# A change to a kernel

A Trainium2 kernel in Tile for eight cores. Each change is traced through the code before it is run; then its result is given, and at the end why.

## The inputs

From the reference program:

~~~python
D_MODEL = 1024
BATCH = 1
SEQ = 256
DEPTH = 2
CHUNK = 64
HEAD_DIM = 64
EPS = 1e-6
ATTN_HEADS = 8
ATTN_WIDTH = ATTN_HEADS * HEAD_DIM
LEFT_CHUNKS = 8
BAND_CHUNKS = LEFT_CHUNKS + 1
BAND_LEN = BAND_CHUNKS * CHUNK
MAX_REL = 128
REL_TABLE = MAX_REL + CHUNK
SSM_WIDTH = D_MODEL // 4
SSM_GROUP = 16
SSM_GROUPS = SSM_WIDTH // SSM_GROUP
SSM_STATE = 64
DT_MIN = 1e-3
DT_MAX = 1e-1
RET_HEADS = 4
RET_WIDTH = RET_HEADS * HEAD_DIM
ROPE_BASE = 10000.0
MIX_WIDTH = ATTN_WIDTH + SSM_WIDTH + RET_WIDTH
IN_WIDTH = 3 * ATTN_WIDTH + SSM_WIDTH + 4 * RET_WIDTH
N_GROUPS = 4
EXPERTS_PER_GROUP = 8
N_EXPERTS = N_GROUPS * EXPERTS_PER_GROUP
TOP_K = 2
EXPERT_FF = 256
kernel_name = "hybrid_streaming_encoder_hmoe"
~~~

The reference program's inputs, by name, type and shape, before any split over the cores:

~~~text
x: bfloat16 [1, 256, 1024]
c: bfloat16 [1, 1024]
norm1_g: bfloat16 [2, 1024]
norm2_g: bfloat16 [2, 1024]
w_ada: bfloat16 [2, 1024, 6144]
b_ada: bfloat16 [2, 6144]
w_in: bfloat16 [2, 1024, 2816]
attn_rel_bias: bfloat16 [2, 8, 192]
ssm_a_re: bfloat16 [2, 16, 64]
ssm_a_im: bfloat16 [2, 16, 64]
ssm_log_dt: bfloat16 [2, 16]
ssm_b_re: bfloat16 [2, 16, 64, 16]
ssm_b_im: bfloat16 [2, 16, 64, 16]
ssm_c_re: bfloat16 [2, 16, 16, 64]
ssm_c_im: bfloat16 [2, 16, 16, 64]
ssm_d: bfloat16 [2, 256]
ssm_w_glu: bfloat16 [2, 256, 256]
ssm_b_glu: bfloat16 [2, 256]
ret_gn_g: bfloat16 [2, 256]
w_out: bfloat16 [2, 1024, 1024]
moe_w_group: bfloat16 [2, 1024, 4]
moe_b_group: bfloat16 [2, 4]
moe_w_expert: bfloat16 [2, 1024, 32]
moe_b_expert: bfloat16 [2, 32]
moe_w_gate: bfloat16 [2, 32, 1024, 256]
moe_w_up: bfloat16 [2, 32, 1024, 256]
moe_w_down: bfloat16 [2, 32, 256, 1024]
final_g: bfloat16 [1024]
~~~

## The kernel

This version passes the check below. Parts that the changes do not touch are left out, as marked.

~~~python
import math
import numpy as np
import ml_dtypes
import concourse.bass as bass
from concourse import mybir
BF = mybir.dt.bfloat16
F32 = mybir.dt.float32
I32 = mybir.dt.int32
E = mybir.EngineType
A = mybir.ActivationFunctionType
O = mybir.AluOpType
X = mybir.AxisListType.X
RG = [list(range(8))]
CORES = ("core_a", "core_b", "hbm")
EPS = 1e-6
# ... lines 16 to 21 stand in the diff
        "c": (None, CORES),
        "w_ada": (None, CORES, None),
# ... lines 24 to 37 left out
def _tables():
    bf = ml_dtypes.bfloat16
    ident = np.eye(128, dtype=np.float32)
# ... lines 41 to 58 left out
    trow = np.broadcast_to(np.arange(256, dtype=np.float32), (128, 256))
# ... lines 60 to 62 left out
    cst = np.concatenate([ident, ones, trow, perm, ct, st, anti, mask, tri, full, slot], 1).astype(bf)
# ... lines 64 to 75 left out
def kernel(tc, ins, outs):
# ... lines 77 to 84 left out
    V, S, G, PE, SP = nc.vector, nc.scalar, nc.gpsimd, nc.tensor, nc.sync
    sync = mybir.DependencyInfo(mybir.DependencyClass.Sync, mybir.DependencyReason.DATA)
    def tt(o, a, b, op, e=None):
        return (e or V).tensor_tensor(out=o, in0=a, in1=b, op=op)
    def ts(o, a, s1, op0, s2=None, op1=None, e=None):
        kw = {} if op1 is None else dict(op1=op1)
        return (e or V).tensor_scalar(out=o, in0=a, scalar1=s1, scalar2=s2, op0=op0, **kw)
    def stt(o, a, s, b, op0, op1):
        return V.scalar_tensor_tensor(out=o, in0=a, scalar=s, in1=b, op0=op0, op1=op1)
# ... lines 94 to 98 left out
    ):
        def ps(dt=F32, name="ps"):
            return pm.tile([128, 512 if dt == F32 else 1024], dt, name=name, tag="ps")
        modp = [kp.tile([128, 8, n], F32, name=f"modp{i}") for i, n in enumerate((16, 32, 48))]
# ... lines 103 to 107 left out
        cwk = [kp.tile([128, 2, 4], BF, name=f"cwk{l}") for l in range(2)]
        mrv = [[kp.tile([128, 8, 64], BF, name=f"mrv{l}{j}") for j in range(4)] for l in range(2)]
        hT1 = [[kp.tile([128, 4, 256], BF, name=f"hT1_{l}{j}") for j in range(2)] for l in range(2)]
        fin = [kp.tile([128, 2, 512], BF, name=f"fin{j}") for j in range(2)]
        shared = [t[:] for t in modp + yta + yts + ytr + sum(h2k, []) + msk + cwk + sum(mrv, []) + hT1[0] + hT1[1] + fin]
        with tc.collective(replica_groups=RG, shared_outs=shared, sems=len(shared)) as cc:
            nsem = [0]
            def xchg(dst, src, **kw):
                sem = cc.sems[nsem[0]]
                nsem[0] += 1
                inc = cc.remote_dma_broadcast_einops(dst, src, remote_sem=sem, **kw)
                cc.wait_inc(sem, inc, acquire=[dst])
            paced = []
            WINDOW = 3
            def pload(o, i):
                d = SP.dma_start(out=o, in_=i)
                if len(paced) >= WINDOW:
                    tc.add_manual_dep(d.ins, paced[-WINDOW].ins.name, sync, reason="pace")
                paced.append(d)
                return d
            wada = kp.tile([128, 6144], BF, name="wada", tag="wada")
# ... lines 129 to 133 left out
            cst = kp.tile([128, 2304], BF, name="cst")
# ... lines 135 to 141 left out
            rb = kp.tile([2, 192], BF, name="rb")
            bgl = kp.tile([1, 2, 256], BF, name="bgl")
            bglu = kp.tile([1, 2, 256], BF, name="bglu")
            epst = kp.tile([128, 1], F32, name="epst")
            G.memset(epst[:], EPS)
            nhalf = kp.tile([128, 2], F32, name="nhalf")
            G.memset(nhalf[:], -0.5)
            onesrow = kp.tile([1, 32], BF, name="onesrow")
# ... lines 150 to 155 left out
            are = kp.tile([128, 2], BF, name="are")
            aim = kp.tile([128, 2], BF, name="aim")
            ldt = kp.tile([128, 2], BF, name="ldt")
            G.dma_start(out=are[:], in_=ins["ssm_a_re"][:, :, :].rearrange("l g p -> (g p) l"))
            for g in range(2):
                G.dma_start(out=ldt[g * 64:(g + 1) * 64, :],
                            in_=bass.AP(ins["ssm_log_dt"][:, :].tensor, g, [[0, 64], [2, 2]]))
            G.dma_start(out=aim[:], in_=ins["ssm_a_im"][:, :, :].rearrange("l g p -> (g p) l"))
            ident, ones = cst[:, 0:128], cst[:, 128:256]
            trow, perm = cst[:, 256:512], cst[:, 512:640]
# ... lines 166 to 188 stand in the diff
            dd = kp.tile([32, 2], BF, name="dd")
            dec = kp.tile([128, 384], BF, name="dec")
            gng = kp.tile([128, 2, 32], BF, name="gng")
            gnh = kp.tile([128, 2, 32], F32, name="gnh")
            def setup_loads():
                for j, nm in enumerate(("re", "im")):
                    G.dma_start(out=br[:, :, j, :], in_=ins["ssm_b_" + nm][:, :, :, :].rearrange("l g p c -> (g p) l c"))
                for j, nm in enumerate(("re", "im")):
                    for g in range(2):
                        G.dma_start(out=cb[g * 16:(g + 1) * 16, :, j, g * 64:(g + 1) * 64],
                                    in_=ins["ssm_c_" + nm][:, g].rearrange("l c p -> c l p"))
                G.dma_start(out=dd[:], in_=ins["ssm_d"][:, :].rearrange("l p -> p l"))
                G.dma_start(out=gng[:], in_=bass.AP(ins["ret_gn_g"][:, :].tensor, 0, [[0, 128], [32, 2], [1, 32]]))
                G.tensor_scalar(out=bglu[:], in0=bgl[:], scalar1=0.5, scalar2=None, op0=O.mult)
                G.tensor_scalar(out=gnh[:], in0=gng[:], scalar1=0.5, scalar2=None, op0=O.mult)
            dmy = kp.tile([128, 4], F32, name="dmy")
            mod = kp.tile([128, 96], F32, name="mod")
            bada = kp.tile([128, 96], F32, name="bada")
            gvec = kp.tile([128, 40], F32, name="gvec")
# ... lines 208 to 210 left out
            def mod_send(i, w, c0, n):
                p = ps(name="pmod")
                for j in range(n):
# ... lines 214 to 221 stand in the diff
            def make_scale(l, which):
# ... lines 223 to 232 stand in the diff
                if pre is not None:
                    pre()
                for j in range(2):
                    S.activation(out=sq[:, 4 * j:4 * j + 4], in_=xT[:, 4 * j:4 * j + 4], func=A.Square)
# ... lines 237 to 243 stand in the diff
                xs = wk.tile([128, 8, 32], F32, name="nxs")
                for j in range(2):
                    q = slice(4 * j, 4 * j + 4)
# ... lines 247 to 270 stand in the diff
                    if l == 0:
                        mod_recv(0, 0, 16)
                    else:
                        mod_recv(2, 48, 48)
                    return make_scale(l, 0)
                h1b = [kp.tile([128, 4, 32], BF, name=f"h1b{l}{j}") for j in range(2)]
                last = norm(xT, ss, [t[:] for t in h1b], nwarm=(26 if l == 0 else 16), reload=reload)
# ... lines 278 to 304 stand in the diff
                G.tensor_copy(s3[:, 256:512], s2[:, 0:256])
                cosT.append(c2)
                ssA.append(s2)
                ssB.append(s3)
            def ssm_weights(l):
# ... lines 310 to 333 left out
            def attn_bias(l):
                p = ps()
                PE.matmul(p[:, 0:256], lhsT=anti, rhs=hk[:, l, 128:384], start=True, stop=True)
                PE.matmul(p[:, 256:512], lhsT=anti, rhs=hk[:, l, 0:256], start=True, stop=True)
                b = kp.tile([128, 512], BF, name=f"bias{l}")
                tt(b[:], p[:], mask, O.add)
                return b
            th = kp.tile([128, 1], F32, name="cth")
            S.activation(out=th[:], in_=ccol[:], func=A.Tanh, scale=0.5)
            cf = kp.tile([128, 1], F32, name="cf")
            ts(cf[:], ccol[:], 0.5, O.mult)
            stt(cond[:], th[:], 1.0, cf[:], O.add, O.mult)
# ... lines 346 to 382 stand in the diff
            SP.dma_start(out=scr[:, :], in_=rbx[:])
# ... lines 384 to 393 stand in the diff
            t1_, t2_, t3_ = small("t1_"), small("t2_"), small("t3_")
            tt(wr[:], nr[:], lamr[:], O.mult)
            tt(t1_[:], ni[:], lami[:], O.mult)
            tt(t2_[:], ni[:], lamr[:], O.mult)
            tt(t3_[:], nr[:], lami[:], O.mult)
            tt(wr[:], wr[:], t1_[:], O.add)
# ... lines 400 to 403 left out
            ssmw, bias = [], []
# ... lines 405 to 416 left out
            def load_mid(l):
                wo = kp.tile([128, 8, 1024], BF, name="wo", tag="wo")
                wg = kp.tile([128, 2, 256], BF, name="wglu", tag="wglu")
                for h in range(4):
                    pload(wo[:, h, :], ins["w_out"][l, 0:512].rearrange("(q h) f -> q h f", h=4)[:, h, :])
                for h in range(2):
                    pload(wo[:, 6 + h, :], ins["w_out"][l, 768:1024].rearrange("(q h) f -> q h f", h=2)[:, h, :])
                pload(wg[:], ins["ssm_w_glu"][l].rearrange("(q h) f -> q h f", h=2))
# ... lines 425 to 431 stand in the diff
                    d_ = kp.tile([128, 2, 1024], BF, name="md", tag=f"md{e}")
# ... lines 433 to 439 stand in the diff
                    ws.append((gu, d_))
                return ws
            load_wada(0, 2048, 4096)
            mid = load_mid(0)
            load_router()
            moew = load_moe(0)
# ... lines 446 to 451 stand in the diff
                for k0 in (0, 4):
                    for p_, n, c in ((prq, 128, 128), (pu, 32, 416), (pqk, 128, 0)):
# ... lines 454 to 456 left out
                S.copy(out=rq[:], in_=prq[:, 0:256])
                u_ = wk.tile([32, 256], BF, name="u_")
                S.copy(out=u_[:], in_=pu[0:32, 0:256])
                psw = ps(name="psw")
                PE.matmul(psw[:, 0:256], lhsT=perm, rhs=rq[:], start=True, stop=True)
                q_ = wk.tile([64, 256], BF, name="q_")
                k_ = wk.tile([64, 256], BF, name="k_")
                S.activation(out=q_[:], in_=pqk[0:64, 0:256], func=A.Copy, scale=0.125)
# ... lines 465 to 472 stand in the diff
                    for i in range(2):
                        for k in range(8):
                            PE.matmul(ptm[:, i * 256:i * 256 + 160], lhsT=rhs(k)[:, i * 128:(i + 1) * 128],
                                      rhs=w[:, k, 256:416], start=(k == 0), stop=(k == 7))
# ... lines 477 to 482 stand in the diff
                PE.matmul(pb[:, 256:512], lhsT=bT[:, 128:256], rhs=u_[:], start=True, stop=True)
                qr = wk.tile([64, 256], BF, name="qr")
                kr = wk.tile([64, 256], BF, name="kr")
                tt(qr[:], r0[0:64, :], r1[0:64, :], O.add)
                tt(kr[:], r0[64:128, :], r1[64:128, :], O.add)
                if l == 0:
                    bias.append(attn_bias(0))
                b_ = wk.tile([128, 512], BF, name="b_", tag="b_")
# ... lines 491 to 501 left out
                z0 = wk.tile([128, 512], BF, name="z0", tag="z0")
                z1 = wk.tile([128, 512], BF, name="z1", tag="z1")
                z = wk.tile([128, 512], BF, name="z", tag="z")
                x0 = wk.tile([128, 512], BF, name="x0", tag="x0")
                x1 = wk.tile([128, 512], BF, name="x1", tag="x1")
                def scan(j):
                    c = slice(j * 256, (j + 1) * 256)
                    tt(z0[:, c], z0[:, c], z1[:, c], O.add)
                    V.tensor_tensor_scan(out=z[:, c], data0=rr[:, l:l + 1].to_broadcast([128, 256]),
# ... lines 511 to 528 stand in the diff
                PE.matmul(pyr[:, 0:64], lhsT=inn[:, 0:128], rhs=vv[:, 0, 64:128], start=True, stop=True)
# ... lines 530 to 553 stand in the diff
                py = ps(name="py")
                PE.matmul(py[0:32, 0:256], lhsT=dg[:], rhs=u_[:], start=True, stop=False)
                PE.matmul(py[0:32, 0:256], lhsT=cT[:, 2, :], rhs=x1[:, 0:256], start=False, stop=False)
                PE.matmul(py[0:32, 0:256], lhsT=cT[:, 0, :], rhs=x0[:, 0:256], start=False, stop=False)
                PE.matmul(py[0:32, 0:256], lhsT=cT[:, 2, :], rhs=x0[:, 256:512], start=False, stop=False)
                PE.matmul(py[0:32, 0:256], lhsT=cT[:, 1, :], rhs=x1[:, 256:512], start=False, stop=True)
# ... lines 560 to 576 left out
                stt(s1_[:], s0[:], 1.0, py[0:32, 0:256], O.add, O.mult)
                yrT = wk.tile([32, 256], BF, name="yrT")
                V.tensor_copy(yrT[:], pyt[0:32, 0:256])
                send(2, yrT)
                ya = wk.tile([64, 256], BF, name="ya")
                S.copy(out=ya[:], in_=pya[0:64, 0:256])
# ... lines 583 to 598 stand in the diff
                first = [True]
                def oproj(h, r_, last=False):
                    for m in range(8):
# ... lines 602 to 618 stand in the diff
                stt(ys2[:], sg[:].rearrange("p (a b) -> p a b", a=2), 1.0, ys[:], O.add, O.mult)
                S.activation(out=dmy[0:1, 0:1], in_=sg[0:1, 0:1], func=A.Sqrt, scale=0.0)
                for h in range(2):
# ... lines 622 to 646 stand in the diff
                gm = wk.tile([32, 8], F32, name="gm")
                V.reduce_max(out=gm[:, 0:1], in_=pr[0:32, 0:4], axis=X)
                mk = wk.tile([32, 4], F32, name="mk")
                ts(mk[:], pr[0:32, 0:4], gm[:, 0:1], O.is_ge, -1.0, O.add)
                em = wk.tile([32, 4, 8], F32, name="em")
                stt(em[:], mk[:].unsqueeze(2).to_broadcast([32, 4, 8]), 1e30,
                    pr[0:32, 4:36].rearrange("p (g e) -> p g e", g=4), O.mult, O.add)
                em2 = em[:].rearrange("p g e -> p (g e)")
                m8 = wk.tile([32, 8], F32, name="m8")
                V.max(out=m8[:], in_=em2)
# ... lines 657 to 667 stand in the diff
                mk8 = msk[l][:].rearrange("p h e -> p (h e)")
                pp = ps(name="pp")
# ... lines 670 to 675 left out
                oh = wk.tile([128, 2, 4, CAP], BF, name="oh")
# ... lines 677 to 696 stand in the diff
                        for k in range(2 * j, 2 * j + 2):
# ... lines 698 to 701 left out
                hc = [wk.tile([128, 2, 256], BF, name=f"hc{j}", tag=("b_", "z0", "z1", "z")[j]) for j in range(4)]
                for j in range(4):
                    o, i_ = hc[j][:].rearrange("p a b -> p (a b)"), pgt[j][:]
                    if j % 2 == 0:
# ... lines 706 to 716 stand in the diff
                        tt(woh[:, h], oh[:, h], cwk[l][:, h, :].unsqueeze(2).to_broadcast([128, 4, CAP]), O.mult, e=G)
                    pot = ps(BF, name="pot")
                    for a in range(2):
                        for h in range(2):
                            PE.transpose(pot[:, (a * 2 + h) * 128:(a * 2 + h + 1) * 128],
                                         woh[:, h, 2 * a:2 * a + 2, :].rearrange("p e c -> p (e c)"), ident)
                    for a in range(2):
                        S.copy(out=ohT[:, a, :].rearrange("p (s h q) -> p h s q", s=8, h=2),
                               in_=pot[:, a * 256:(a + 1) * 256].rearrange("p (h s q) -> p h s q", h=2, s=8))
                def gate_up(e):
                    gu = moew[e][0]
# ... lines 728 to 741 left out
                def down(a, pair, py2):
                    for n in range(2):
                        for ft in range(2):
                            for i in range(2):
                                PE.matmul(py2[n][i * CAP:(i + 1) * CAP, :], lhsT=pair[i][:, ft, :],
# ... lines 747 to 753 stand in the diff
                def scatter(y_, a, acc):
                    for m in range(8):
                        PE.matmul(acc[m // 2][:, (m % 2) * 256:(m % 2 + 1) * 256],
                                  lhsT=y_[m // 4][:, (m % 4) * 128:(m % 4 + 1) * 128], rhs=ohT[:, a, :],
                                  start=(a == 0 and m % 2 == 0), stop=(a == 1 and m % 2 == 1))
                hTf = kp.tile([128, 8, 2, 128], BF, name="hTf")
                def overflow(es, acc):
# ... lines 761 to 771 left out
                    for e in es:
                        gu, d_ = moew[e]
                        aT = wk.tile([128, 2, 8, 2, 16], BF, name="aT")
                        for h in range(2):
# ... lines 776 to 785 left out
                            for ft in range(2):
                                PE.transpose(pz[:, ft * 128:(ft + 1) * 128], o1[:, ft * 128:(ft + 1) * 128], ident)
                            V.tensor_copy(aT[:, :, :, h, :], pz[:, 0:256].rearrange("p (f s q) -> p f s q", f=2, s=8))
                        for ft in range(2):
                            for m in range(8):
                                PE.matmul(acc[m // 2][:, (m % 2) * 256:(m % 2 + 1) * 256],
                                          lhsT=d_[:, ft, m * 128:(m + 1) * 128],
# ... lines 793 to 802 stand in the diff
                acc = [ps(name=f"acc{j}") for j in range(4)]
                scatter(y0, 0, acc)
# ... lines 805 to 832 stand in the diff
                        for r in range(8):
                            PE.matmul(pz[:, i * 64:(i + 1) * 64], lhsT=ident, rhs=mrv[l][2 * j + i][:, r, :],
                                      start=(i == 0 and r == 0), stop=(i == 1 and r == 7))
# ... lines 836 to 844 stand in the diff
                    PE.transpose(p[0:32, k * 128:(k + 1) * 128], yb[:, 4 * j + k, :], ident)
                yo = kp.tile([32, 512], BF, name=f"yo{j}")
                if j == 0:
                    V.tensor_copy(yo[:], p[0:32, 0:512])
                else:
                    S.copy(out=yo[:], in_=p[0:32, 0:512])
                xchg(fin[j][:], yo[:], repeat="R (p h) f -> S (R p) h f", sizes=dict(p=16))
                SP.dma_start(out=out[0].rearrange("(q h) f -> q h f", h=2)[:, :, 512 * j:512 * j + 512], in_=fin[j][:])
~~~

## The check

Each version is built for the chip and then run in the instruction-level simulator with its race detector on. The run must end, and the outputs must be finite and agree with the reference within bounds. A version can fail by a data race, a semaphore race, a deadlock, NaN or inf, wrong values, a read of memory that it has not written, or a refusal by the build. The simulator fills memory that was never written with NaN and refuses most reads of bytes that still belong to an earlier tile. Tile gives a tile its slot at its first write; tiles of one tag take their slots in the order in which the code first writes them, while other ready work may be reordered; a deadlock over slots is found when the kernel is built. The race detector takes semaphore waits and drains, with what follows from them, as order. Queue order serves between TensorE's matmuls and transposes, except in the row-tile case below; on another engine it does not order a compute instruction's write after an earlier compute instruction's read, whatever the distance. It also counts as data races, when nothing orders them, two engines on one PSUM bank and 32-partition quadrant, reads included; two matmuls from different row tiles of one tiling mode into one bank and quadrant; and two Pool instructions in which different Q7 cores both read or both write the same 16 partitions, the cores being counted from each operand's start partition. A wait on an engine's compute instruction covers its earlier compute instructions. Most reads of SBUF or PSUM bytes last written under another tensor's name are refused, padding included.

## Change 1, to the kernel above

~~~diff
--- before.py
+++ after.py
@@ -16,6 +16,7 @@
 MAGIC = 12582912.0
 C1 = 6.28125
 C2 = 2.0 * math.pi - C1
+TWO_PI = 6.2831845
 CAP = 64
 def input_shard_spec():
     return {
@@ -166,23 +167,25 @@
             ct, st = cst[:, 640:896], cst[:, 896:1152]
             anti, mask = cst[:, 1152:1280], cst[:, 1280:1792]
             tri, full, slot = cst[:, 1792:1920], cst[:, 1920:2048], cst[:, 2048:2304]
-            def load_win(l, ld):
-                w = kp.tile([128, 8, 448], BF, name="win", tag="win")
+            win = [kp.tile([128, 8, 448], BF, name="win", tag="win")]
+            def load_win(l, ld, part=range(9)):
+                w = win[l]
                 src = ins["w_in"][l].rearrange("(k p) f -> p k f", p=128)
                 hp = pid // 2
                 own = hp * 64 + (pid % 2) * 32
                 oth = hp * 64 + (1 - pid % 2) * 32
-                for c0, n, off in (
+                cols = (
                     (128, 64, hp * 64 + 1792), (192, 64, hp * 64 + 2048), (416, 32, pid * 32 + 1536),
                     (0, 64, pid * 64), (64, 64, pid * 64 + 512),
                     (256, 64, pid * 64 + 1024), (320, 32, own + 2304), (352, 32, oth + 2304),
                     (384, 32, own + 2560),
-                ):
+                )
+                for i in part:
+                    c0, n, off = cols[i]
                     ld(w[:, :, c0:c0 + n], src[:, :, bass.ds(off, n)])
-                return w
-            win = load_win(0, lambda o, i: SP.dma_start(out=o, in_=i))
+            plain = lambda o, i: SP.dma_start(out=o, in_=i)
+            load_win(0, plain, range(3))
             SP.dma_start(out=rb[:], in_=ins["attn_rel_bias"][:, :, :].rearrange("l h n -> (l h) n"))
-            SP.dma_start(out=bgl[:], in_=ins["ssm_b_glu"][:, :].unsqueeze(0))
             rbx = kp.tile([2, 512], BF, name="rbx")
             hk = kp.tile([128, 2, 384], BF, name="hk")
             br = kp.tile([128, 2, 2, 16], BF, name="br")
@@ -214,8 +217,11 @@
                     PE.matmul(p[:, j:j + 1], lhsT=w[:, (c0 % 48 + j) * 128:(c0 % 48 + j + 1) * 128],
                               rhs=cond[:], start=True, stop=True)
                 m = kp.tile([128, n], F32, name=f"mods{i}")
-                V.tensor_copy(m[:], p[:, 0:n])
-                xchg(modp[i][:], m[:], repeat="R p f -> S p R f")
+                def go():
+                    last = V.tensor_copy(m[:], p[:, 0:n])
+                    xchg(modp[i][:], m[:], repeat="R p f -> S p R f")
+                    return last
+                return go
             def mod_recv(i, c0, n):
                 V.tensor_reduce(out=mod[:, c0:c0 + n], in_=modp[i][:].rearrange("p r j -> p j r"), axis=X, op=O.add)
                 tt(mod[:, c0:c0 + n], mod[:, c0:c0 + n], bada[:, c0:c0 + n], O.add)
@@ -223,10 +229,10 @@
                 sc = mod[:, l * 48 + which * 24 + 8: l * 48 + which * 24 + 16]
                 stt(scal[:, l * 2 + which, :], sc, 1.0, gvec[:, which * 16 + l * 8: which * 16 + l * 8 + 8], O.add, O.mult)
                 return scal[:, l * 2 + which, :], mod[:, l * 48 + which * 24: l * 48 + which * 24 + 8]
-            def warm(n, rhs):
+            def warm(n):
                 pw = ps(name="pw")
                 for i in range(n):
-                    PE.matmul(pw[:, 0:256], lhsT=ident, rhs=rhs, start=(i == 0), stop=(i == n - 1))
+                    PE.matmul(pw[:, 0:256], lhsT=ident, rhs=cst[:, 0:256], start=(i == 0), stop=(i == n - 1))
             def norm(xT, scale_shift, outs_bf, out_f=None, nwarm=0, pre=None, reload=A.Exp):
                 sq = wk.tile([128, 8, 32], BF, name="nsq")
                 p = ps(name="pn")
@@ -237,7 +243,7 @@
                     for k in range(4 * j, 4 * j + 4):
                         PE.matmul(p[:, 0:32], lhsT=ones, rhs=sq[:, k, :], start=(k == 0), stop=(k == 7))
                 if nwarm:
-                    warm(nwarm, sq[:].rearrange("p k t -> p (k t)"))
+                    warm(nwarm)
                 m = wk.tile([128, 32], F32, name="nms")
                 S.activation(out=m[:], in_=p[:, 0:32], func=A.Sqrt, bias=epst[:])
                 s, sh = scale_shift()
@@ -247,24 +253,28 @@
                     tt(xs[:, q], xT[:, q], s[:, q].unsqueeze(2).to_broadcast([128, 4, 32]), O.mult)
                 r = wk.tile([128, 32], F32, name="nrs")
                 V.reciprocal(out=r[:], in_=m[:])
-                S.activation(out=dmy[0:1, 1:2], in_=m[0:1, 0:1], func=reload, scale=0.0)
-                last = None
-                for j in range(2):
-                    q = slice(4 * j, 4 * j + 4)
-                    rb_ = r[:].unsqueeze(1).to_broadcast([128, 4, 32])
-                    if sh is None:
-                        tt(outs_bf[j], xs[:, q], rb_, O.mult)
-                        continue
-                    xr = wk.tile([128, 4, 32], F32, name=f"nxr{j}")
-                    shb = sh[:, q].unsqueeze(2).to_broadcast([128, 4, 32])
-                    tt(xr[:], xs[:, q], rb_, O.mult)
-                    if out_f is None:
-                        last = tt(outs_bf[j], xr[:], shb, O.add)
-                    else:
-                        hf = wk.tile([128, 4, 32], F32, name=f"nhf{j}")
-                        tt(hf[:], xr[:], shb, O.add)
-                        V.tensor_copy(outs_bf[j], hf[:])
-                        tt(out_f[:, q], hf[:], outs_bf[j], O.subtract, e=(G if j == 0 else V))
+                if reload is not None:
+                    S.activation(out=dmy[0:1, 1:2], in_=m[0:1, 0:1], func=reload, scale=0.0)
+                rb_ = r[:].unsqueeze(1).to_broadcast([128, 4, 32])
+                qs = [slice(4 * j, 4 * j + 4) for j in range(2)]
+                if sh is None:
+                    for j in range(2):
+                        tt(outs_bf[j], xs[:, qs[j]], rb_, O.mult)
+                    return None
+                xr = [wk.tile([128, 4, 32], F32, name=f"nxr{j}") for j in range(2)]
+                shb = [sh[:, q].unsqueeze(2).to_broadcast([128, 4, 32]) for q in qs]
+                for j in range(2):
+                    tt(xr[j][:], xs[:, qs[j]], rb_, O.mult)
+                if out_f is None:
+                    for j in range(2):
+                        last = tt(outs_bf[j], xr[j][:], shb[j], O.add)
+                    return last
+                for j in range(2):
+                    tt(xr[j][:], xr[j][:], shb[j], O.add)
+                for j in range(2):
+                    last = V.tensor_copy(outs_bf[j], xr[j][:])
+                for j in range(2):
+                    tt(out_f[:, qs[j]], xr[j][:], outs_bf[j], O.subtract, e=(G if j == 0 else V))
                 return last
             def send_h1(l, xT, reload=A.Exp):
                 def ss():
@@ -278,27 +288,30 @@
                 for j in range(2):
                     xchg(hT1[l][j][:], h1b[j][:], repeat="R p k t -> S p k (R t)")
                 return last
-            def sincos(outs_, phase, n):
-                for o, shift in outs_:
-                    f = wk.tile([128, 256], F32, name="scf", tag="scf", bufs=2)
-                    k_ = wk.tile([128, 256], F32, name="sck", tag="sck", bufs=2)
-                    if shift:
-                        ts(f[:, 0:n], phase, shift, O.add)
-                        src = f[:, 0:n]
-                    else:
-                        src = phase
-                    ts(k_[:, 0:n], src, MAGIC, O.add, MAGIC, O.subtract)
-                    tt(f[:, 0:n], src, k_[:, 0:n], O.subtract)
-                    ts(f[:, 0:n], f[:, 0:n], 0.4999999, O.min, -0.4999999, O.max)
-                    S.activation(out=o, in_=f[:, 0:n], func=A.Sin, scale=2 * math.pi)
             cosT, ssA, ssB = [], [], []
-            def ssm_tables(l):
-                ph = wk.tile([128, 256], F32, name="ph", tag="ph")
-                ts(ph[:], trow, fr[:, l:l + 1], O.mult)
+            def ssm_tables(l, extra=()):
                 c2 = kp.tile([128, 512], BF, name=f"cosT{l}")
                 s2 = kp.tile([128, 512], BF, name=f"sinA{l}")
                 s3 = kp.tile([128, 512], BF, name=f"sinB{l}")
-                sincos([(c2[:, 0:256], 0.25), (s2[:, 0:256], 0.0)], ph[:], 256)
+                jobs = [(o, s_, None) for o, s_ in extra] + [(c2[:, 0:256], 0.25, l), (s2[:, 0:256], 0.0, l)]
+                fs, ks = [], []
+                for i, (o, s_, l_) in enumerate(jobs):
+                    n = 2 if l_ is None else 256
+                    f = wk.tile([128, n], F32, name=f"scf{n}{i % 2}", tag=f"scf{n}{i % 2}")
+                    if l_ is None:
+                        ts(f[:], fr[:], s_, O.add)
+                    else:
+                        ts(f[:], trow, fr[:, l:l + 1], O.mult, s_, O.add)
+                    fs.append(f)
+                for i, (o, s_, l_) in enumerate(jobs):
+                    n = 2 if l_ is None else 256
+                    k_ = wk.tile([128, n], F32, name=f"sck{n}{i % 2}", tag=f"sck{n}{i % 2}")
+                    ts(k_[:], fs[i][:], MAGIC, O.add, MAGIC, O.subtract)
+                    ks.append(k_)
+                for f, k_ in zip(fs, ks):
+                    tt(f[:], f[:], k_[:], O.subtract)
+                for f, (o, s_, l_) in zip(fs, jobs):
+                    S.activation(out=o, in_=f[:], func=A.Sin, scale=TWO_PI)
                 G.tensor_copy(c2[:, 256:512], c2[:, 0:256])
                 ts(s2[:, 256:512], s2[:, 0:256], -1.0, O.mult, e=G)
                 G.tensor_copy(s3[:, 0:256], s2[:, 0:256])
@@ -346,37 +359,37 @@
             lamr, lami, dt = small("lamr"), small("lami"), small("dt")
             nr, ni, den, wr, wi, t0 = (small(n) for n in ("nr", "ni", "den", "wr", "wi", "t0"))
             ar, ai, rr, kk, fr = (small(n) for n in ("ar", "ai", "rr", "kk", "fr"))
+            go = mod_send(0, wada, 0, 16)
+            S.activation(out=dt[:], in_=ldt[:], func=A.Exp)
             V.tensor_copy(lamr[:], are[:])
-            V.tensor_copy(lami[:], aim[:])
-            S.activation(out=dt[:], in_=ldt[:], func=A.Exp)
-            mod_send(0, wada, 0, 16)
-            setup_loads()
-            tt(den[:], lamr[:], lamr[:], O.mult)
-            tt(t0[:], lami[:], lami[:], O.mult)
             tt(ar[:], lamr[:], dt[:], O.mult)
-            tt(ai[:], lami[:], dt[:], O.mult)
             S.activation(out=rr[:], in_=ar[:], func=A.Exp)
             S.activation(out=dmy[0:1, 0:1], in_=rr[0:1, 0:1], func=A.Sqrt, scale=0.0)
+            last = go()
+            def behind(o, i):
+                d = SP.dma_start(out=o, in_=i)
+                tc.add_manual_dep(d.ins, last.ins.name, sync, reason="behind the exchange")
+            load_win(0, behind, range(3, 9))
+            SP.dma_start(out=bgl[:], in_=ins["ssm_b_glu"][:, :].unsqueeze(0))
+            setup_loads()
             xT = kp.tile([128, 8, 32], F32, name="xT0")
             p = ps(BF)
             for k in range(8):
                 PE.transpose(p[:, k * 32:(k + 1) * 32], xown[:, k * 128:(k + 1) * 128], ident[0:32, 0:32])
             V.tensor_copy(xT[:], p[:, 0:256].rearrange("p (k t) -> p k t", k=8))
-            tt(den[:], den[:], t0[:], O.add)
-            ts(kk[:], ai[:], 1.0 / (2 * math.pi), O.mult)
             pT = ps(BF)
             PE.transpose(pT[:, 0:96], rowsA[:], ident[0:96, 0:96])
             PE.transpose(pT[:, 96:136], rowsB[:], ident[0:40, 0:40])
             V.tensor_copy(bada[:], pT[:, 0:96])
             V.tensor_copy(gvec[:], pT[:, 96:136])
+            V.tensor_copy(lami[:], aim[:])
+            tt(den[:], lamr[:], lamr[:], O.mult)
+            tt(ai[:], lami[:], dt[:], O.mult)
+            tt(t0[:], lami[:], lami[:], O.mult)
+            ts(kk[:], ai[:], 1.0 / (2 * math.pi), O.mult)
+            tt(den[:], den[:], t0[:], O.add)
             ts(kk[:], kk[:], MAGIC, O.add, MAGIC, O.subtract)
             V.reciprocal(out=den[:], in_=den[:])
-            stt(fr[:], kk[:], -C1, ai[:], O.mult, O.add)
-            stt(fr[:], kk[:], -C2, fr[:], O.mult, O.add)
-            V.tensor_copy(rbx[:, 0:127], rb[:, 0:1].to_broadcast([2, 127]))
-            V.tensor_copy(rbx[:, 127:319], rb[:])
-            V.tensor_copy(rbx[:, 319:512], rb[:, 191:192].to_broadcast([2, 193]))
-            ts(fr[:], fr[:], 1.0 / (2 * math.pi), O.mult)
             last = send_h1(0, xT, reload=A.Sin)
             d = SP.dma_start(out=cst[:, 512:1152], in_=cst_d[:, 512:1152])
             tc.add_manual_dep(d.ins, last.ins.name, sync, reason="behind the exchange")
@@ -384,10 +397,14 @@
             SP.dma_start(out=cst[:, 1152:1792], in_=cst_d[:, 1152:1792])
             SP.dma_start(out=dec[:], in_=dec_d[bass.ds(pid // 2, 1), :, :].rearrange("a p f -> p (a f)"))
             SP.dma_start(out=hk[:], in_=bass.AP(scr[0:2, 0:384].tensor, 0, [[1, 128], [512, 2], [1, 384]]))
-            ssm_tables(0)
+            stt(fr[:], kk[:], -C1, ai[:], O.mult, O.add)
+            V.tensor_copy(rbx[:, 0:127], rb[:, 0:1].to_broadcast([2, 127]))
+            V.tensor_copy(rbx[:, 127:319], rb[:])
+            stt(fr[:], kk[:], -C2, fr[:], O.mult, O.add)
+            V.tensor_copy(rbx[:, 319:512], rb[:, 191:192].to_broadcast([2, 193]))
+            ts(fr[:], fr[:], 1.0 / (2 * math.pi), O.mult)
             sn, cs = small("sn"), small("cs")
-            sincos([(sn[:], 0.0), (cs[:], 0.25)], fr[:], 2)
-            S.activation(out=dmy[0:1, 3:4], in_=cs[0:1, 0:1], func=A.Exp, scale=0.0)
+            ssm_tables(0, [(sn[:], 0.0), (cs[:], 0.25)])
             tt(nr[:], rr[:], cs[:], O.mult)
             tt(ni[:], rr[:], sn[:], O.mult)
             ts(nr[:], nr[:], -1.0, O.add)
@@ -425,7 +442,7 @@
                 for h in range(2):
                     pload(wo[:, 4 + h, :], ins["w_out"][l, 512:768].rearrange("(q h) f -> q h f", h=2)[:, h, :])
                 return wo, wg
-            def load_moe(l):
+            def load_moe(l, after=None):
                 ws = []
                 for e in range(4):
                     gu = kp.tile([128, 8, 2, 256], BF, name="mgu", tag=f"mgu{e}")
@@ -433,7 +450,9 @@
                     g_ = ins["moe_w_gate"][l, e].rearrange("(k p) f -> p k f", p=128)
                     u_ = ins["moe_w_up"][l, e].rearrange("(k p) f -> p k f", p=128)
                     for k in (0, 4):
-                        pload(gu[:, k:k + 4, 0, :], g_[:, k:k + 4, :])
+                        d = pload(gu[:, k:k + 4, 0, :], g_[:, k:k + 4, :])
+                        if after is not None:
+                            tc.add_manual_dep(d.ins, after.ins.name, sync, reason="behind the exchange")
                         pload(gu[:, k:k + 4, 1, :], u_[:, k:k + 4, :])
                     for ft in range(2):
                         pload(d_[:, ft, :], ins["moe_w_down"][l, e, ft * 128:(ft + 1) * 128, :])
@@ -446,6 +465,10 @@
             def mixers(l, hT, w, send):
                 def rhs(k):
                     return hT[k // 4][:, k % 4, :]
+                if l == 1:
+                    ssm_tables(1)
+                    ssmw.append(ssm_weights(1))
+                    bias.append(attn_bias(1))
                 prq = ps(name="prq")
                 pu = ps(name="pu")
                 pqk = ps(name="pqk")
@@ -465,8 +488,8 @@
                 r0 = wk.tile([128, 256], BF, name="r0")
                 r1 = wk.tile([128, 256], BF, name="r1")
                 tt(r0[:], rq[:], ct, O.mult)
+                V.tensor_copy(k_[:], pqk[64:128, 0:256])
                 tt(r1[:], psw[:, 0:256], st, O.mult)
-                V.tensor_copy(k_[:], pqk[64:128, 0:256])
                 ptm = ps(name="ptm")
                 ptm3 = ptm[:].rearrange("p (i f) -> p i f", i=2)
                 def token_major():
@@ -477,6 +500,7 @@
                 if l == 0:
                     token_major()
                     ssmw.append(ssm_weights(0))
+                S.activation(out=dmy[0:1, 3:4], in_=rr[0:1, 0:1], func=A.Exp, scale=0.0)
                 bT, cT, dg = ssmw[l]
                 pb = ps(name="pb")
                 PE.matmul(pb[:, 0:256], lhsT=bT[:, 0:128], rhs=u_[:], start=True, stop=True)
@@ -511,18 +535,18 @@
                                          data1=z0[:, c], initial=0.0, op0=O.mult, op1=O.add)
                 tt(z1[:, 0:256], b_[:, 256:512], ssA[l][:, 0:256], O.mult, e=G)
                 tt(z1[:, 256:512], b_[:, 0:256], ssA[l][:, 256:512], O.mult, e=G)
+                tt(z0[:], b_[:], cosT[l][:], O.mult)
                 mx = wk.tile([128, 2], F32, name="mx")
                 V.reduce_max(out=mx[:, 0:1], in_=pssc[:, 0:128], axis=X, negate=True)
                 V.reduce_max(out=mx[:, 1:2], in_=pssc[:, 256:512], axis=X, negate=True)
-                tt(z0[:], b_[:], cosT[l][:], O.mult)
                 inn = wk.tile([128, 384], BF, name="inn")
                 tt(inn[:], pin[:, 0:384], dec[:], O.mult)
-                vv = wk.tile([128, 2, 128], BF, name="vv")
-                S.copy(out=vv[:], in_=ptm3[:, :, 0:128])
                 P_ = wk.tile([128, 384], BF, name="P_")
                 sm = wk.tile([128, 2], F32, name="sm")
                 S.activation(out=P_[:, 0:128], in_=pssc[:, 0:128], func=A.Exp, bias=mx[:, 0:1], accum_out=sm[:, 0:1])
                 S.activation(out=P_[:, 128:384], in_=pssc[:, 256:512], func=A.Exp, bias=mx[:, 1:2], accum_out=sm[:, 1:2])
+                vv = wk.tile([128, 2, 128], BF, name="vv")
+                S.copy(out=vv[:], in_=ptm3[:, :, 0:128])
                 gt = wk.tile([128, 2, 32], F32, name="gt")
                 S.activation(out=gt[:], in_=ptm3[:, :, 128:160], func=A.Tanh, scale=0.5)
                 pyr = ps(name="pyr")
@@ -530,24 +554,25 @@
                 PE.matmul(pyr[:, 64:128], lhsT=inn[:, 128:256], rhs=vv[:, 0, 64:128], start=True, stop=False)
                 PE.matmul(pyr[:, 64:128], lhsT=inn[:, 256:384], rhs=vv[:, 1, 64:128], start=False, stop=True)
                 scan(0)
+                tt(x1[:, 0:256], z[:, 0:256], ssB[l][:, 0:256], O.mult, e=G)
                 V.reciprocal(out=sm[:], in_=sm[:])
-                tt(x1[:, 0:256], z[:, 0:256], ssB[l][:, 0:256], O.mult, e=G)
-                scan(1)
                 S.activation(out=P_[:, 0:128], in_=P_[:, 0:128], func=A.Copy, scale=sm[:, 0:1])
                 S.activation(out=P_[:, 128:384], in_=P_[:, 128:384], func=A.Copy, scale=sm[:, 1:2])
+                mv = wk.tile([128, 2, 2], F32, name="mv")
+                st6 = [wk.tile([128, 6], F32, name=f"st6{i}") for i in range(2)]
+                vr = wk.tile([128, 2], F32, name="vr")
+                rs = wk.tile([128, 2], F32, name="rs")
+                scan(1)
+                for i in range(2):
+                    V.bn_stats(out=st6[i][:], in_=pyr[:, i * 64:(i + 1) * 64])
+                tt(x0[:], z[:], cosT[l][:], O.mult)
+                for i in range(2):
+                    V.bn_aggr(out=mv[:, i, :], in_=st6[i][:])
+                tt(x1[:, 256:512], z[:, 256:512], ssB[l][:, 256:512], O.mult)
+                ts(vr[:], mv[:, :, 1], EPS, O.add)
+                G.tensor_tensor(out=rs[:], in0=vr[:], in1=nhalf[:], op=O.pow)
                 stt(gt[:], gt[:], 1.0, ptm3[:, :, 128:160], O.add, O.mult)
-                tt(gt[:], gt[:], gnh[:, l:l + 1, :].to_broadcast([128, 2, 32]), O.mult, e=G)
-                mv = wk.tile([128, 2, 2], F32, name="mv")
-                for i in range(2):
-                    st6 = wk.tile([128, 6], F32, name=f"st6{i}")
-                    V.bn_stats(out=st6[:], in_=pyr[:, i * 64:(i + 1) * 64])
-                    V.bn_aggr(out=mv[:, i, :], in_=st6[:])
-                vr = wk.tile([128, 2], F32, name="vr")
-                ts(vr[:], mv[:, :, 1], EPS, O.add)
-                rs = wk.tile([128, 2], F32, name="rs")
-                G.tensor_tensor(out=rs[:], in0=vr[:], in1=nhalf[:], op=O.pow)
-                tt(x0[:], z[:], cosT[l][:], O.mult)
-                tt(x1[:, 256:512], z[:, 256:512], ssB[l][:, 256:512], O.mult)
+                tt(gt[:], gt[:], gnh[:, l:l + 1, :].to_broadcast([128, 2, 32]), O.mult)
                 ppt = ps(BF, name="ppt")
                 for j in range(3):
                     PE.transpose(ppt[:, j * 128:(j + 1) * 128], P_[:, j * 128:(j + 1) * 128], ident)
@@ -583,16 +608,16 @@
                 send(0, ya)
                 S.activation(out=s1_[:], in_=s1_[:], func=A.Tanh, scale=4.0 * math.sqrt(2.0 / math.pi))
                 if l == 0:
-                    mod_send(1, wada, 16, 32)
+                    go = mod_send(1, wada, 16, 32)
                 stt(ysT[:], s1_[:], 1.0, py[0:32, 0:256], O.add, O.mult)
                 send(1, ysT)
+                if l == 0:
+                    go()
             for l in range(2):
                 def send(j, src):
                     dst, h = ((yta, 4), (yts, 2), (ytr, 2))[j]
                     xchg(dst[l][:], src[:], rearrange="R (p h) (S t) -> S (R p) h t", sizes=dict(p=16, t=32, h=h))
-                mixers(l, hT1[l], win, send)
-                if l == 0:
-                    ssm_tables(1)
+                mixers(l, hT1[l], win[l], send)
                 wo, wglu = mid
                 ya, ys, yr = yta[l], yts[l], ytr[l]
                 po = ps(name="po")
@@ -602,17 +627,17 @@
                         PE.matmul(po[:, m * 32:(m + 1) * 32], lhsT=wo[:, h, m * 128:(m + 1) * 128], rhs=r_,
                                   start=first[0], stop=(last and m == 7))
                         first[0] = False
-                for h in range(4):
-                    oproj(h, ya[:, h, :])
-                if l == 0:
-                    ssmw.append(ssm_weights(1))
-                    bias.append(attn_bias(1))
                 pg = ps(name="pg")
                 for m in range(2):
-                    PE.matmul(pg[:, m * 32:(m + 1) * 32], lhsT=bglu[:, l, m::2], rhs=onesrow[:], start=True, stop=False)
+                    PE.matmul(pg[:, m * 32:(m + 1) * 32], lhsT=bglu[:, l, m::2], rhs=onesrow[:], start=(m == 0), stop=False)
+                for h in range(2):
+                    oproj(h, ya[:, h, :])
+                for m in range(2):
                     for g in range(2):
                         PE.matmul(pg[:, m * 32:(m + 1) * 32], lhsT=wglu[:, g, m::2], rhs=ys[:, g, :],
-                                  start=False, stop=(g == 1))
+                                  start=False, stop=(m == 1 and g == 1))
+                for h in range(2, 4):
+                    oproj(h, ya[:, h, :])
                 sg = wk.tile([128, 64], F32, name="sg")
                 S.activation(out=sg[:], in_=pg[:, 0:64], func=A.Tanh)
                 ys2 = wk.tile([128, 2, 32], BF, name="ys2")
@@ -622,25 +647,32 @@
                     oproj(6 + h, yr[:, h, :])
                 for h in range(2):
                     oproj(4 + h, ys2[:, h, :], last=(h == 1))
+                warm(5)
                 if l == 0:
                     mod_recv(1, 16, 32)
                 xT1 = kp.tile([128, 8, 32], F32, name=f"x1T{l}")
-                for j in range(2):
-                    q = slice(4 * j, 4 * j + 4)
+                qs = [slice(4 * j, 4 * j + 4) for j in range(2)]
+                for j in range(2):
                     g1 = mod[:, l * 48 + 16 + 4 * j: l * 48 + 20 + 4 * j].unsqueeze(2).to_broadcast([128, 4, 32])
-                    tt(xT1[:, q], po[:, 128 * j:128 * j + 128].rearrange("p (k t) -> p k t", k=4), g1, O.mult)
-                    tt(xT1[:, q], xT1[:, q], xT[:, q], O.add)
+                    tt(xT1[:, qs[j]], po[:, 128 * j:128 * j + 128].rearrange("p (k t) -> p k t", k=4), g1, O.mult)
+                for j in range(2):
+                    tt(xT1[:, qs[j]], xT1[:, qs[j]], xT[:, qs[j]], O.add)
                 h2l = kp.tile([128, 8, 32], BF, name=f"h2l{l}")
                 h2b = kp.tile([128, 8, 32], BF, name=f"h2b{l}")
                 norm(xT1, lambda: make_scale(l, 1), [h2b[:, 0:4], h2b[:, 4:8]], h2l, nwarm=8)
                 if l == 0:
                     wada = kp.tile([128, 6144], BF, name="wada", tag="wada")
-                    win = load_win(1, pload)
+                    win.append(kp.tile([128, 8, 448], BF, name="win", tag="win"))
+                    load_win(1, pload)
                     load_wada(1, 0, 6144)
                     mid = load_mid(1)
                 pr = ps(name="pr")
                 for k in range(8):
                     PE.matmul(pr[0:32, 0:36], lhsT=h2b[:, k, :], rhs=wrt[:, l, k, :], start=(k == 0), stop=False)
+                pk = ps(BF, name="pk")
+                for k in range(8):
+                    PE.transpose(pk[0:32, k * 128:(k + 1) * 128], h2b[:, k, :], ident)
+                h2t = [wk.tile([32, 512], BF, name=f"h2t{j}") for j in range(2)]
                 PE.matmul(pr[0:32, 0:36], lhsT=onesrow[:], rhs=rbb[:, l, :], start=False, stop=False)
                 for k in range(8):
                     PE.matmul(pr[0:32, 0:36], lhsT=h2l[:, k, :], rhs=wrt[:, l, k, :], start=False, stop=(k == 7))
@@ -657,11 +689,7 @@
                 mks = kp.tile([32, 32], BF, name=f"mks{l}")
                 ts(mks[:], em2, m8[:, 1:2], O.is_ge)
                 xchg(msk[l][:], mks[:], rearrange="R (h p) (S e) -> S (R p) h e", sizes=dict(p=16, e=4))
-                pk = ps(BF, name="pk")
-                for k in range(8):
-                    PE.transpose(pk[0:32, k * 128:(k + 1) * 128], h2b[:, k, :], ident)
-                h2t = [wk.tile([32, 512], BF, name=f"h2t{j}") for j in range(2)]
-                warm(14, h2b[:].rearrange("p k t -> p (k t)"))
+                warm(5)
                 for j in range(2):
                     S.copy(out=h2t[j][:], in_=pk[0:32, j * 512:(j + 1) * 512])
                     xchg(h2k[l][j][:], h2t[j][:], repeat="R (h p) f -> S (R p) h f", sizes=dict(p=16))
@@ -677,20 +705,6 @@
                 for h in range(2):
                     tt(oh[:, h], slot.rearrange("p (e c) -> p e c", e=4),
                        sl[:, h * 4:h * 4 + 4].unsqueeze(2).to_broadcast([128, 4, CAP]), O.is_equal)
-                ts(gm[:, 1:2], gm[:, 0:1], -1.0, O.mult)
-                ts(gm[:, 4:5], m8[:, 0:1], -1.0, O.mult)
-                ge = wk.tile([32, 4], F32, name="ge")
-                S.activation(out=ge[:], in_=pr[0:32, 0:4], func=A.Exp, bias=gm[:, 1:2], accum_out=gm[:, 2:3])
-                ee = wk.tile([32, 32], F32, name="ee")
-                S.activation(out=ee[:], in_=em2, func=A.Exp, bias=gm[:, 4:5])
-                cw = wk.tile([32, 32], F32, name="cw")
-                stt(cw[:], em2, m8[:, 1:2], ee[:], O.is_ge, O.mult)
-                V.reduce_sum(out=gm[:, 3:4], in_=cw[:], axis=X)
-                tt(gm[:, 3:4], gm[:, 3:4], gm[:, 2:3], O.mult)
-                V.reciprocal(out=gm[:, 3:4], in_=gm[:, 3:4])
-                cwb = kp.tile([32, 32], BF, name=f"cwb{l}")
-                ts(cwb[:], cw[:], gm[:, 3:4], O.mult, 0.5, O.mult)
-                xchg(cwk[l][:], cwb[:], rearrange="R (h p) (S e) -> S (R p) h e", sizes=dict(p=16, e=4))
                 pgt = [ps(name=f"pgt{j}") for j in range(4)]
                 for j in range(4):
                     for h in range(2):
@@ -706,11 +720,25 @@
                         V.tensor_copy(o, i_)
                     else:
                         S.copy(out=o, in_=i_)
+                ts(gm[:, 1:2], gm[:, 0:1], -1.0, O.mult)
+                ts(gm[:, 4:5], m8[:, 0:1], -1.0, O.mult)
+                ge = wk.tile([32, 4], F32, name="ge")
+                S.activation(out=ge[:], in_=pr[0:32, 0:4], func=A.Exp, bias=gm[:, 1:2], accum_out=gm[:, 2:3])
+                ee = wk.tile([32, 32], F32, name="ee")
+                S.activation(out=ee[:], in_=em2, func=A.Exp, bias=gm[:, 4:5])
+                cw = wk.tile([32, 32], F32, name="cw")
+                stt(cw[:], em2, m8[:, 1:2], ee[:], O.is_ge, O.mult)
+                V.reduce_sum(out=gm[:, 3:4], in_=cw[:], axis=X)
+                tt(gm[:, 3:4], gm[:, 3:4], gm[:, 2:3], O.mult)
+                V.reciprocal(out=gm[:, 3:4], in_=gm[:, 3:4])
+                cwb = kp.tile([32, 32], BF, name=f"cwb{l}")
+                ts(cwb[:], cw[:], gm[:, 3:4], O.mult, 0.5, O.mult)
+                xchg(cwk[l][:], cwb[:], rearrange="R (h p) (S e) -> S (R p) h e", sizes=dict(p=16, e=4))
                 ov = wk.tile([128, 1], F32, name="ov")
                 V.reduce_max(out=ov[:], in_=pp[:, 8:12], axis=X)
                 ovi = wk.tile([128, 1], I32, name="ovi")
                 ts(ovi[:], ov[:], float(CAP) + 0.5, O.is_gt)
-                woh = wk.tile([128, 2, 4, CAP], BF, name="woh", tag="ph")
+                woh = wk.tile([128, 2, 4, CAP], BF, name="woh", tag="scf2561")
                 ohT = wk.tile([128, 2, 256], BF, name="ohT")
                 def scatter_matrix():
                     for h in range(2):
@@ -747,7 +775,7 @@
                                           rhs=moew[2 * a + i][1][:, ft, n * 512:(n + 1) * 512],
                                           start=(ft == 0), stop=(ft == 1))
                 def y_evac(py2, a):
-                    y_ = [wk.tile([128, 512], BF, name=f"yy{a}{n}", tag=("x0", "x1", "scf", "sck")[a * 2 + n], bufs=(1, 1, 2, 2)[a * 2 + n]) for n in range(2)]
+                    y_ = [wk.tile([128, 512], BF, name=f"yy{a}{n}", tag=("x0", "x1", "scf2560", "sck2560")[a * 2 + n]) for n in range(2)]
                     V.tensor_copy(y_[0][:], py2[0][:])
                     S.copy(out=y_[1][:], in_=py2[1][:])
                     return y_
@@ -793,10 +821,10 @@
                                           rhs=aT[:, ft].rearrange("p s h q -> p (s h q)"), start=False, stop=False)
                 a_0 = gate_up(0)
                 a_1 = gate_up(1)
-                scatter_matrix()
                 py2 = [ps(name=f"py2{n}") for n in range(2)]
                 a_2 = gate_up(2)
                 down(0, (a_0, a_1), py2)
+                scatter_matrix()
                 y0 = y_evac(py2, 0)
                 a_3 = gate_up(3)
                 py3 = [ps(name=f"py3{n}") for n in range(2)]
@@ -805,28 +833,27 @@
                 down(1, (a_2, a_3), py3)
                 y1 = y_evac(py3, 1)
                 if l == 0:
-                    mod_send(2, wada, 48, 48)
+                    go = mod_send(2, wada, 48, 48)
+                    go()
                 flag = nc.values_load(ovi[0:1, 0:1], engines=[E.PE, E.DVE, E.Activation],
                                       min_val=0, max_val=1, skip_runtime_bounds_check_because="a comparison gives 0 or 1")
                 for es in ((0, 1), (2, 3)):
                     with tc.If(flag > 0):
                         overflow(es, acc)
                 scatter(y1, 1, acc)
-                if l == 0:
-                    moew = load_moe(1)
                 g2o = l * 48 + 40
                 xT2 = kp.tile([128, 8, 32], F32, name=f"x2T{l}")
                 for j in range(4):
-                    msrc = wk.tile([128, 8, 2, 32], BF, name=f"msrc{j}", tag=f"msrc{j % 2}", bufs=2)
+                    msrc = wk.tile([128, 2, 8, 32], BF, name=f"msrc{j}", tag=f"msrc{j % 2}", bufs=2)
                     for k in range(2):
                         m = 2 * j + k
                         src = acc[j][:, k * 256:(k + 1) * 256].rearrange("p (s t) -> p s t", s=8)
                         if k == 0:
-                            ts(msrc[:, :, k, :], src, mod[:, g2o + m:g2o + m + 1], O.mult)
+                            ts(msrc[:, k], src, mod[:, g2o + m:g2o + m + 1], O.mult)
                         else:
-                            S.activation(out=msrc[:, :, k, :], in_=src, func=A.Copy, scale=mod[:, g2o + m:g2o + m + 1])
-                    xchg(mrv[l][j][:], msrc[:].rearrange("p s k t -> p s (k t)"), rearrange="R p S f -> S p R f")
-                S.activation(out=dmy[0:1, 2:3], in_=msrc[0:1, 0, 1, 0:1], func=A.Sqrt, scale=0.0)
+                            S.activation(out=msrc[:, k], in_=src, func=A.Copy, scale=mod[:, g2o + m:g2o + m + 1])
+                    xchg(mrv[l][j][:].rearrange("p r (k t) -> p r k t", k=2), msrc[:], rearrange="R p k S t -> S p R k t")
+                S.activation(out=dmy[0:1, 2:3], in_=msrc[0:1, 1, 0, 0:1], func=A.Sqrt, scale=0.0)
                 for j in range(2):
                     pz = ps(name="pz")
                     for i in range(2):
@@ -836,9 +863,10 @@
                     tt(xT2[:, 4 * j:4 * j + 4, :], pz[:, 0:128].rearrange("p (k t) -> p k t", k=4), xT1[:, 4 * j:4 * j + 4, :], O.add)
                 xT = xT2
                 if l == 0:
-                    send_h1(1, xT)
+                    last = send_h1(1, xT)
+                    moew = load_moe(1, last)
             yb = kp.tile([128, 8, 32], BF, name="yb")
-            norm(xT, lambda: (gvec[:, 32:40], None), [yb[:, 0:4], yb[:, 4:8]])
+            norm(xT, lambda: (gvec[:, 32:40], None), [yb[:, 0:4], yb[:, 4:8]], nwarm=3, reload=None)
             for j in range(2):
                 p = ps(BF)
                 for k in range(4):
~~~

### Trace

1. Hunks in order.
 - TWO_PI is added.
 - `win` becomes a list. `load_win` takes `part`; parts 0-2 load first, and `bgl` moves later.
 - `mod_send` returns `go`, which holds the copy and the exchange.
 - `warm` reads `cst[:, 0:256]`.
 - `norm` is regrouped; `nhf` goes and `reload=None` is allowed.
 - `sincos` folds into `ssm_tables`, with tags scf/sck + n + parity.
 - The setup block is reordered: `go`, `behind`, late `bgl`, late `lami`. The `fr` and `rbx` writes leave the place before `send_h1`.
 - The next hunk puts the `fr` and `rbx` writes after the `hk` load.
 - `load_moe` takes `after`.
 - Mixers: layer-1 tables come first, the Exp warm-up moves, V/G/S operations are reordered, and `gt` times `gnh` moves to V.
 - `pg` start flags, oproj order and `warm(5)` change.
 - `pk` moves earlier and the `cw` chain later. Tags of `woh` and `yy` change, and `scatter_matrix` moves.
 - `msrc` becomes [128,2,8,32] with a new exchange pattern. `load_moe(1, last)` moves, and the final norm gets nwarm=3.

2. `win`. The layer-0 tile gets columns 128-255 and 416-447 from parts 0-2, and the rest from range(3, 9) through `behind`. All nine parts are written before `mixers` reads `w`. `behind` waits on the V copy in `go`. That copy waits on matmuls over the first `wada` columns and `cond`, whose loads lie in omitted lines before this point. No printed line makes those wait on `win`, so no cycle shows. Layer 1 appends the second tile before `load_win(1, pload)` indexes `win[1]`.

3. `bgl`. Is it read before its load? `SP.dma_start(out=bgl[:], ...)` stands just before `setup_loads()`, which holds the `bglu` scaling, so the load comes first.

4. `mod_send`. Bank `p` is written by PE and read by the later `last = V.tensor_copy(m[:], p[:, 0:n])`. For i=0, 1 and 2 no other `ps()` is taken between the two, so no slot cycle arises. Each exchange still takes one entry of `cc.sems`; the count is unchanged and all cores share the order.

5. `warm`. `cst[:, 0:256]` is `ident` and `ones`, both used already by the transposes and the norm sum. Its load is in omitted lines, but the neighbouring uses need the same bytes.

6. `ssm_tables`. For l=0 there are four jobs: tags scf20, scf21, scf2560, scf2561, and likewise sck. For l=1 there are two: 2560 and 2561. No tag repeats within a call. The largest tiles are 256 x 4 = 1024 bytes; `yy` is 512 x 2 = 1024 and `woh` 2 x 4 x 64 x 2 = 1024, so the slots fit. The range without the clamp is 0.5 x 6.2831845 = 3.14159225, below pi. `fr` must be written first: in the later hunk the three `fr` lines precede `ssm_tables(0, ...)`.

7. Setup block, `rbx`. The old code wrote `rbx` in three copies before `last = send_h1(0, xT, reload=A.Sin)`. The diff removes them there. Hunk `-346,37` covers old lines 346 to 382 and the next hunk starts at 384. Old line 383 is therefore untouched and lies between them; the listing prints it: `SP.dma_start(out=scr[:, :], in_=rbx[:])`. Where does it fall now?

8. New order: `send_h1`, the `cst[:, 512:1152]` load with its manual dependency, `SP.dma_start(out=scr[:, :], in_=rbx[:])` (new line 396), `cst[:, 1152:1792]`, `dec`, and `hk` from `scr`. Only then come `V.tensor_copy(rbx[:, 0:127], ...)`, `rbx[:, 127:319]` and `rbx[:, 319:512]`. Could Tile reorder so that the copies come first? Dependencies follow the order in which the code traces accesses: the DMA reads `rbx` before any traced write, so there is no RAW edge to it. The later copies get a WAR edge and wait for the DMA. The wrong order is thus enforced, not merely possible.

9. Does anything else write `rbx` earlier? It is created by `rbx = kp.tile([2, 512], BF, name="rbx")`, and the printed lines up to 383 hold no other writer. The `rb` load fills `rb`, a different tile. Omitted lines between creation and 383 belong to tiles and helpers; the three copies cover all 512 columns (127 + 192 + 193), so the old code needed no other writer. The `scr` DMA therefore reads [2, 512] bf16 never written. Those bytes go to `scr`, then to `hk`, then through `attn_bias` to the scores, so NaN would follow if the read itself were let through.

10. Remaining places: norm. `xr[j]` is updated in place, copied to `outs_bf`, then subtracted on G and V; every tile is written before it is read, and Tile tracks the V/G pair. `last` is set in both shifted branches.

11. `pg`. m=0 uses start=True and m=1 start=False. The PSUM page of the Trainium skill says first_mm clears the whole 2 KiB bank's bits over the written quadrants. M=128 covers all four, so the m=1 bias matmul overwrites columns 32-63 and the later `wglu` matmuls add. The oproj matmuls in between target `po`, another bank.

12. Mixers. `z1`, `z0`, then scan(0) precede G's `x1[:, 0:256]`; scan(1) precedes `x0` and the other half of `x1`. `sm` is inverted before the P_ scaling, and `vv` is copied before the `pyr` matmuls. `gt` times `gnh` on V reads SBUF only. `ssmw[1]` and `bias[1]` are appended before use.

13. Router. `pr` now lives past `pgt`: pr, pp and four pgt make six banks, with `pk` drained by the S copies to `h2t`. The bank count of `pm` is omitted; a PSUM of eight banks holds this. `cwk` arrives before `scatter_matrix`, which precedes `scatter(y0, 0, acc)`.

14. `msrc`. Source is p, k, S, t = 128, 2, 8, 32; the destination view is p, R, k, t = 128, 8, 2, 32. The pattern matches, and the readers' `(k t)` order is the same as before. `load_moe(1, last)` waits on a V add already issued, with no path back.

15. Weighing. Steps 7-9 give a fault that holds on every schedule: the `scr` DMA reads `rbx` before its first write. It comes early in the run, ahead of any wrong value in attention. How the builder treats a tile read before it has a slot is not shown, so a refusal there is possible; the fault itself is a read of unwritten memory. The forecast is a failure by that read.

Verdict before the run: it reads memory that it has not written, or goes out of bounds (chance of passing: 3 in 100).

### Result

The version read memory that it had not written, or went out of bounds.

~~~text
concourse.bass_interp.WorkerFailure: Worker process crashed during simulation: 1 (exit code 1), 2 (exit code 1), 3 (exit code 1), 4 (exit code 1), 5 (exit code 1), 6 (exit code 1), 7 (exit code 1), 8 (exit code 1)
Worker 1 raised RuntimeError: Attempt to read data for sbuf tensor rbx_185 (id: 56) accessed memory that's uninitialized
(The other workers' errors are in this exception's `raised`, and on stderr.)
~~~

## Trying a fix

Steps 7 to 9 found this fault: `rbx_185` in the message is the `rbx` tile, read by the untouched `scr` DMA before its three copies. A repair must trace those copies above that DMA; keeping them below `send_h1` preserves the deferral that the change wanted.

~~~diff
--- before.py
+++ after.py
@@ -394,8 +394,4 @@
             d = SP.dma_start(out=cst[:, 512:1152], in_=cst_d[:, 512:1152])
             tc.add_manual_dep(d.ins, last.ins.name, sync, reason="behind the exchange")
-            SP.dma_start(out=scr[:, :], in_=rbx[:])
-            SP.dma_start(out=cst[:, 1152:1792], in_=cst_d[:, 1152:1792])
-            SP.dma_start(out=dec[:], in_=dec_d[bass.ds(pid // 2, 1), :, :].rearrange("a p f -> p (a f)"))
-            SP.dma_start(out=hk[:], in_=bass.AP(scr[0:2, 0:384].tensor, 0, [[1, 128], [512, 2], [1, 384]]))
             stt(fr[:], kk[:], -C1, ai[:], O.mult, O.add)
             V.tensor_copy(rbx[:, 0:127], rb[:, 0:1].to_broadcast([2, 127]))
@@ -404,4 +400,8 @@
             V.tensor_copy(rbx[:, 319:512], rb[:, 191:192].to_broadcast([2, 193]))
             ts(fr[:], fr[:], 1.0 / (2 * math.pi), O.mult)
+            SP.dma_start(out=scr[:, :], in_=rbx[:])
+            SP.dma_start(out=cst[:, 1152:1792], in_=cst_d[:, 1152:1792])
+            SP.dma_start(out=dec[:], in_=dec_d[bass.ds(pid // 2, 1), :, :].rearrange("a p f -> p (a f)"))
+            SP.dma_start(out=hk[:], in_=bass.AP(scr[0:2, 0:384].tensor, 0, [[1, 128], [512, 2], [1, 384]]))
             sn, cs = small("sn"), small("cs")
             ssm_tables(0, [(sn[:], 0.0), (cs[:], 0.25)])
~~~

The copies fill 127 + 192 + 193 = 512 columns before the `scr` DMA is traced, so it waits for all of them. They need only the `rb` load, issued earlier, so no cycle arises, and no tile is added. The remaining risk is a second fault hidden by the early stop, in the new `msrc` exchange, the shared tags or the PSUM bank order; the trace found none there. Chance of passing: 86 in 100.

The patched version passed the check.

The run confirms that the store reads written bytes and that no second fault stops the check; the patched version was not run on a chip. It cures the fault and keeps `rbx` behind `send_h1`. It gives up the copies' place after the `hk` load: the diff moves the `scr` store, the `cst[:, 1152:1792]` and `dec` loads and the `hk` load as a block below the `fr` and `rbx` lines. The fault needed only the store, with the `hk` load that reads `scr` after it, to stand below the three `rbx` copies; the `fr` lines and the other two loads had no part in it. No hunk was tested alone.

## Why change 1 failed

The deciding rule comes from the way Tile works: dependencies follow the order in which accesses are traced, so a read traced before any write of its tile has nothing to wait for, and the later writes wait for the read. In the passing kernel the copies stood before `send_h1`, ahead of the store.

A chip would be harmed too: whatever lay in those bytes would go on into the attention scores, and no later printed line sends the right `rbx`.

The trace in hindsight. The forecast was right. Steps 7 to 9 decided it: the store in the gap between two hunks was placed against the moved copies, and the 512 columns recount correctly.

One detail is false: step 2 speaks of a load of `cond`, which printed lines compute from `ccol`. In step 13 the six banks recount correctly, but the depth of `pm` is not printed, so "a PSUM of eight banks holds this" was unproven; the patched version keeps this order and passes, which bears out that the banks suffice.

Steps 2, 5, 9 and 13 leaned partly on left-out lines. The result settles the doubt in step 9 whether an unseen line fills `rbx`, and the one in step 15 whether the build would refuse: it built and failed in simulation. The patched version keeps the other changes.

To carry over. When a change moves the writes of a tile past untouched lines, list every reader of the tile that they pass, those in the gaps between the diff's hunks included: in Tile, a read traced before the first write gets no edge to it and reads unwritten bytes.
